# A change to a kernel

A Trainium2 kernel in Tile. Each change is traced through the code before it is run; then its result is given, and at the end why.

## The inputs

From the reference program:

~~~python
D_MODEL = 1024
BATCH = 1
SEQ = 512
DEPTH = 2
N_A_LAYERS = DEPTH // 2
N_B_LAYERS = DEPTH - N_A_LAYERS
D_FF = ((8 * D_MODEL // 3 + 255) // 256) * 256
N_FFN_PER_LAYER = 2
POOL_WINDOWS = (2, 4, 8, 16)
POOL_GROUPS = len(POOL_WINDOWS)
POOL_GROUP_DIM = D_MODEL // POOL_GROUPS
ATTN_GROUPS = ((128, 1), (512, 4), (2048, 16))
N_ATTN_GROUPS = len(ATTN_GROUPS)
HEAD_DIM = 64
HEADS_PER_GROUP = D_MODEL // (2 * HEAD_DIM)
QKV_WIDTH = N_ATTN_GROUPS * HEADS_PER_GROUP * HEAD_DIM
O_WIDTH = HEADS_PER_GROUP * HEAD_DIM
ROPE_THETA = 10000.0
N_NORMS_PER_LAYER = 6
RMS_EPS = 1e-6
NEG_BIG = -1e30
CTX_LEN = 256
GRID_W = 64
N_MIXERS = 4
GROUP_W = D_MODEL // N_MIXERS
D_MIX = GROUP_W * N_MIXERS
HG_DK = 64
HG_DV = 64
HG_HEADS = GROUP_W // HG_DV
HG_CHUNK = 64
GA_HEADS = GROUP_W // HEAD_DIM
GA_KV = GA_HEADS // 2
DF_V = 64
DF_QK = DF_V // 2
DF_HEADS = GROUP_W // DF_V
WN_HEADS = GROUP_W // HEAD_DIM
WN_KV = WN_HEADS // 2
WINDOW = 128
Q_BLOCK = 128
LN_EPS = 1e-5
def setup_inputs(seed=0):
    out = dict(first_inputs(seed))
    for name, value in second_inputs(seed + 1).items():
        if name != "x":
            out[name + "_2"] = value
    return out
def setup_inputs(seed=0):
    import zlib
    import numpy as np
    out = dict(_drawn_inputs(seed))
    spreads = {}
    factors = {'ctx_2': 8.0,
     'c_ctx_2': 4.564,
     'b_ada_2': 7.286,
     'hg_lb_logits_2': 8.0,
     'hg_norm_g_2': 8.0,
     'ga_q_norm_g_2': 8.0,
     'ga_k_norm_g_2': 8.0,
     'df_lambda_2': 8.0,
     'df_subln_g_2': 8.0,
     'wn_sink_2': 8.0}
    for name, (base, spread) in spreads.items():
        noise = np.random.default_rng([zlib.crc32(name.encode()), seed]).standard_normal(out[name].shape)
        drawn = base * np.exp(spread * noise) if base else spread * noise
        out[name] = __import__('jax').numpy.asarray(drawn.astype(out[name].dtype))
    for name, factor in factors.items():
        out[name] = (out[name] * factor).astype(out[name].dtype)
    return out
~~~

## The kernel

This version passes the check below. Parts that the changes do not touch are left out, as marked.

~~~python
import copy
import itertools
import math
from contextlib import ExitStack, contextmanager
import numpy as np
import concourse.bass as bass
import concourse.tile as tile
from concourse import mybir
F32 = mybir.dt.float32
F32R = mybir.dt.float32r
I32 = mybir.dt.int32
AF = mybir.ActivationFunctionType
# ... lines 13 to 15 left out
P = 128
S = 512
D = 1024
NK = D // P
DFF = 2816
NF = DFF // P
NT = S // P
DEPTH = 2
SCHED = "P0 a R g G2 G0 ss D Q Q D D Q D Q sss R D D Q Q Q Q D D R b P1 D D Q Q Q Q D D R Q D Q D D Q sss Q D R w G4 N G6"
# ... lines 25 to 30 stand in the diff
WINDOWS = (2, 4, 8, 16)
def f32(a):
    return a.bitcast(F32)
def constants():
    c = {}
    c["ident"] = np.eye(P, dtype=np.float32)
    c["mean"] = np.full((P, P), 1.0 / D, np.float32)
# ... lines 38 to 48 left out
    c["invc"] = inv.reshape(P, 64)
    freq = np.float32(10000.0) ** (-np.arange(0, 64, 2, dtype=np.float32) / np.float32(64))
    c["freq"] = np.broadcast_to(freq.astype(np.float32), (P, 32)).copy()
    t = np.arange(S)
    for dim in (64, 32):
# ... lines 54 to 59 left out
        put = lambda a: np.ascontiguousarray(a.reshape(NT, P, dim).transpose(1, 0, 2)).reshape(P, NT * dim)
# ... lines 61 to 72 left out
    c["diag"] = (s64 == t64).astype(np.float32)
    reset = np.ones((P, S), np.float32)
# ... lines 75 to 77 left out
class Kernel:
    def __init__(self, ctx, tc, I, C, out):
        self.ctx, self.tc, self.nc, self.I, self.C, self.out = ctx, tc, tc.nc, I, C, out
        e = ctx.enter_context
# ... lines 82 to 87 stand in the diff
        st = ExitStack()
        return st, st.enter_context(self.tc.tile_pool(name=name, bufs=1, space=PSUM, reuse_waits="tile"))
    def pg(self):
        return self.ps.tile([P, 2, 512], F32, tag="s", bufs=2, name=self.name("pg"))
    def bank(self):
        return self.ps.tile([P, 512], F32, tag="s", bufs=4, name=self.name("bank"))
    def pm(self, dt=F32):
        return self.ps.tile([P, 512], dt, tag="m", bufs=self.mbufs, name=self.name("pm"))
    def pv(self):
        return self.ps.tile([P, 512], F32, tag="v", bufs=1, name=self.name("pv"))
    def pn(self):
        return self.ps.tile([P, 512], F32, tag="n", bufs=1, name=self.name("pn"))
    def const(self, k, dt=F32, pool=None):
        a = self.C[k]
        t = (pool or self.cpool).tile(list(a.shape), dt, name="c_" + k, tag="c_" + k)
        self.nc.sync.dma_start(t, a)
        return t
    def columns(self, rows_list, pool=None, ps=None):
        nc = self.nc
        tot = sum(r.shape[0] for r in rows_list)
# ... lines 108 to 110 left out
        for r in rows_list:
            nc.sync.dma_start(t[o:o + r.shape[0], :], r)
            o += r.shape[0]
        ps = self.pm() if ps is None else ps
        nc.tensor.transpose(ps[:, :tot], t, self.ident[:tot, :tot])
        c = pool.tile([P, tot], F32, name=self.name("cols"), tag=self.name("colst"))
        nc.vector.tensor_copy(c, ps[:, :tot])
        return c
    def raw(self, parts, shape):
        t = self.wpool.tile(shape, F32, tag="wr", bufs=self.wbufs[0], name=self.name("wr"))
# ... lines 121 to 137 stand in the diff
            for k in range(a, b):
                self.mm3(out, (h[:, k - a, :], l[:, k - a, :]), xs[k], k == ks[0][0], k == ks[-1][1] - 1)
    def mm3(self, out, w, x, first, last):
# ... lines 141 to 147 stand in the diff
        e = self.c1.enter_context
        self.dp = e(tc.tile_pool(name="d", bufs=1, space=bass.MemoryType.DRAM, reuse_waits="tile"))
        self.hp = e(tc.tile_pool(name="h", bufs=1, reuse_waits="tile"))
        self.wpool = e(tc.tile_pool(name="w", bufs=1, reuse_waits="tile"))
        self.xp = e(tc.tile_pool(name="x", bufs=1, reuse_waits="tile"))
        self.cb = ExitStack()
        e = self.cb.enter_context
        self.fp = e(tc.tile_pool(name="f", bufs=1, reuse_waits="tile"))
        self.k1 = e(tc.tile_pool(name="c1", bufs=1, reuse_waits="tile"))
        self.pp = e(tc.tile_pool(name="p", bufs=1, reuse_waits="tile"))
        self.tp = e(tc.tile_pool(name="t", bufs=1, reuse_waits="tile"))
        self.psx, self.ps = self.psum("ps1")
        self.mbufs = 1
    def close1(self):
        self.cb.close()
        self.psx.close()
# ... lines 164 to 176 stand in the diff
        half = self.k1.tile([P, 96], F32, name="half")
        nc.vector.tensor_scalar(half, cols[:, :96], 0.5, None, ALU.mult)
        self.hgain = lambda l, n, k: half[:, (l * 6 + n) * NK + k:(l * 6 + n) * NK + k + 1]
        self.eps = self.cpool.tile([P, 1], F32, name="eps")
        nc.vector.memset(self.eps, RMS_EPS)
        self.lneps = self.cpool.tile([P, 1], F32, name="lneps")
# ... lines 183 to 199 stand in the diff
        nc = self.nc
        xh = self.xp.tile([P, S], F32R, tag=f"xh{k}", bufs=1, name=self.name("xh"))
# ... lines 202 to 207 stand in the diff
        ps = self.pm()
        n = 2 * NT if both else NT
# ... lines 210 to 227 stand in the diff
        nc.scalar.activation(R, ps, AF.Copy)
        return r, R
    def squares(self, tiles):
        nc = self.nc
        acc = None
        for k, t in enumerate(tiles):
            sq = self.tmp("sq", 2)
            nc.scalar.activation(sq, t, AF.Square)
            if acc is None:
                acc = sq
            elif k < NK - 1:
                nw = self.tmp("acc", 2)
                nc.gpsimd.tensor_tensor(nw, acc, sq, ALU.add)
                acc = nw
            else:
# ... lines 243 to 249 stand in the diff
            nc.vector.tensor_tensor(t, f[k], R, ALU.mult)
            nc.vector.scalar_tensor_tensor(self.h[k], t, gain(k), self.h[k], ALU.mult, ALU.add)
            if nextgain is not None:
                xs.append(self.operand(nextgain, k))
            else:
                xs.append(after(self.h[k], k))
        if nextgain is None:
# ... lines 257 to 262 stand in the diff
        elif k < NK - 1:
            nw = self.tmp("acc", 2)
            self.nc.vector.tensor_tensor(nw, self._acc, sq, ALU.add)
            self._acc = nw
        else:
            return self._acc, sq
    def ffn(self, xs, R, Wg, Wu, Wd):
# ... lines 270 to 272 left out
        facc = [None] * NK
        gu = self._gu(xs, R, Wg, Wu)
        done = 0
        stats = None
        for r, ks in enumerate(rounds):
# ... lines 278 to 280 left out
            for f in range(NK):
                out = self.bank()
                self.dot(out, Wd, f * P, self._ptiles, ks)
                if r == 0:
                    facc[f] = self.fp.tile([P, S], F32, tag=f"facc{f}", bufs=1, name=self.name("facc"))
                    nc.scalar.activation(facc[f], out, AF.Copy)
                else:
                    nc.vector.tensor_tensor(facc[f], out, facc[f], ALU.add)
                if r == len(rounds) - 1:
# ... lines 290 to 295 stand in the diff
        for f in range(NF):
            slot = [self.bank(), self.bank()]
            if f == 0:
                first = slot
                continue
            if f == 1:
                for a, b in ks:
                    for g in range(2):
                        for n, W in enumerate((Wg, Wu)):
                            h, l = self.chunk(W, a, b, g * P)
# ... lines 306 to 308 left out
            else:
                for n, W in enumerate((Wg, Wu)):
# ... lines 311 to 313 left out
    def _act(self, f, slot, R):
        nc = self.nc
        a, t, b = self.tmp("a", 3), self.tmp("a", 3), self.tmp("b")
# ... lines 317 to 322 left out
    def ptile(self, tag):
        return self.pp.tile([P, S], F32, tag=tag, bufs=7, name=self.name(tag))
    def split_p(self, src):
        nc = self.nc
        ph = self.pp.tile([P, S], F32R, tag="ph", bufs=7, name=self.name("ph"))
        pl = self.pp.tile([P, S], F32R, tag="pl", bufs=7, name=self.name("pl"))
# ... lines 329 to 335 stand in the diff
        for a, b in ks:
            for f in range(4):
                h, l = self.chunk(W, a, b, f * P)
                for k in range(a, b):
                    self.mm3(outs[f], (h[:, k - a, :], l[:, k - a, :]), xs[k], k == 0, k == n - 1)
        for f in range(4):
            evac(f, outs[f])
        for f in range(4, NK):
# ... lines 344 to 349 stand in the diff
        def ev_u(f, out):
            g = f // 2
            w = WINDOWS[g]
            u = self.tmp("b", 2, n=S + 16)
# ... lines 354 to 356 left out
            while sh < w:
                lo += sh
                nw = self.tmp("a", 3, n=S + 16)
                nc.vector.tensor_tensor(nw[:, lo:], cur[:, lo:], cur[:, lo - sh:S + 16 - sh], ALU.add)
                cur, sh = nw, sh * 2
            p = self.tmp("t")
            nc.vector.scalar_tensor_tensor(p, cur[:, 16:], 1.0 / w, u[:, 16:], ALU.mult, ALU.subtract)
            nc.vector.tensor_tensor(p[:, :16], cur[:, 16:32], self.invc[:, 16 * g:16 * g + 16], ALU.mult)
            nc.vector.tensor_tensor(p[:, :16], p[:, :16], u[:, 16:32], ALU.subtract)
            pt[f] = self.split_p(p)
        self.gemm_a(I["pool_w_in"][0], xs, ev_u)
        wg = I["pool_w_group"][0].rearrange("g (k p) c -> p (g k) c", p=P)
        ys = []
        for f in range(NK):
            g, j = f // 2, f % 2
            if j == 0:
                w = self.split_w(self.raw([((slice(None),) * 3, wg[:, 2 * g:2 * g + 2])], [P, 2, 256]))
            out = self.bank()
            for k in range(2):
                self.mm3(out, [a[:, k, j * P:(j + 1) * P] for a in w], pt[2 * g + k], k == 0, k == 1)
            yh = self.xp.tile([P, S], F32R, tag=f"xh{f}", bufs=1, name=self.name("yh"))
            yl = self.xp.tile([P, S], F32R, tag=f"xl{f}", bufs=1, name=self.name("yl"))
# ... lines 379 to 384 stand in the diff
        facc = []
        stats = []
        def ev(f, out):
            if len(ys) == NK:
                t = self.fp.tile([P, S], F32, tag=f"facc{f}", bufs=1, name=self.name("facc"))
            else:
                t = self.ptile(("ph", "pl")[f // 4])
            nc.vector.tensor_copy(t, out)
            facc.append(t)
# ... lines 394 to 400 stand in the diff
        freq = self.const("freq", pool=self.k1)
        pi = self.k1.tile([P, NT], I32, name="pos_i")
        nc.sync.dma_start(pi, self.I["positions"].rearrange("o (j p) -> p (o j)", p=P), allow_slow_non_contiguous=True)
        pos = self.k1.tile([P, NT], F32, name="pos_f")
        nc.vector.tensor_copy(pos, pi)
        ang = self.k1.tile([P, NT, 32], F32, name="ang")
        nc.vector.tensor_tensor(ang, pos[:, :, None].broadcast_to([P, NT, 32]), freq[:, None, :].broadcast_to([P, NT, 32]), ALU.mult)
        c1, c2 = 6.28125, 0.0019350051879882812
        c3 = 2 * math.pi - c1 - c2
        tabs = []
        for nm, turn in (("sin", 0.0), ("cos", 0.25)):
            t = self.tmp("a", 3, n=128).rearrange("p (j c) -> p j c", j=NT)
            nc.vector.tensor_scalar(t, ang, 1 / (2 * math.pi), turn, ALU.mult, ALU.add)
            ni = self.tmp("b", 2, I32, n=128).rearrange("p (j c) -> p j c", j=NT)
            nc.vector.tensor_copy(ni, t)
            n = self.tmp("a", 3, n=128).rearrange("p (j c) -> p j c", j=NT)
            nc.vector.tensor_copy(n, ni)
            r = self.tmp("t", 2, n=128).rearrange("p (j c) -> p j c", j=NT)
            nc.vector.scalar_tensor_tensor(r, n, -c1, ang, ALU.mult, ALU.add)
            nc.vector.scalar_tensor_tensor(r, n, -c2, r, ALU.mult, ALU.add)
            nc.vector.scalar_tensor_tensor(r, n, -c3, r, ALU.mult, ALU.add)
            if turn:
                nc.vector.tensor_scalar(r, r, turn * 2 * math.pi, None, ALU.add)
            nc.vector.tensor_scalar(r, r, 3.1415925, -3.1415925, ALU.min, ALU.max)
            o = self.k1.tile([P, NT, 32], F32, name=nm)
            nc.scalar.activation(o, r, AF.Sin)
            tabs.append(o)
        self.sin1, self.cos1 = tabs
    def rope_tables(self, R, scale, tile):
        tabs = []
        for src in self.turns:
            t = tile()
            self.nc.vector.scalar_tensor_tensor(t, src, scale, R, ALU.mult, ALU.mult)
            tabs.append(t)
        return tabs
    def turn_tables(self, tabs):
        nc = self.nc
        self.turns = []
        for src, sign in zip(tabs, (-1.0, 1.0)):
            ps = self.bank()
            for j in range(NT):
                row = self.tmp("b", 2, n=P).rearrange("p (h u d) -> p h u d", h=2, u=2)
                for u in range(2):
                    nc.vector.tensor_scalar(row[:, :, u], src[:, j, None, :].broadcast_to([P, 2, 32]), 1.0 if u else sign, None, ALU.mult)
                nc.tensor.transpose(ps[:, j * P:(j + 1) * P], row.rearrange("p h u d -> p (h u d)"), self.ident)
            t = self.k1.tile([P, S], F32, name=self.name("turn"))
            nc.scalar.activation(t, ps, AF.Copy)
            self.turns.append(t)
        self.turns.reverse()
    def rotated(self, ps, tabs, g, out):
        nc = self.nc
        c, s = tabs
        t1, t2 = self.tmp("a", 3), self.tmp("b")
# ... lines 454 to 460 left out
    def qkv_chunk(self, W, k, c0, *where):
        return self.split_w(self.raw([((slice(None), g), W[k * P:(k + 1) * P, g * 512 + c0:g * 512 + c0 + P]) for g in range(3)], [P, 3, P]).rearrange("p g c -> p (g c)"), *where)
    def gemm_qkv(self, W, c0, xs):
        outs = [self.bank()[:, :384] for _ in range(NT)]
        for k in range(NK):
            h, l = self.qkv_chunk(W, k, c0)
            for j in range(NT):
                out = outs[j]
                xh, xl = (t[:, j * P:(j + 1) * P] for t in xs[k])
                mm = self.nc.tensor.matmul
                mm(out, xh, h, start=k == 0, stop=False)
                mm(out, xh, l, start=False, stop=False)
                mm(out, xl, h, start=False, stop=k == NK - 1)
        return outs
    def turned(self, rows, g):
        ps = self.pm()
        for j in range(NT):
            self.nc.tensor.transpose(ps[:, j * P:(j + 1) * P], rows[j][:, g * P:(g + 1) * P], self.ident)
# ... lines 479 to 481 left out
    def shared_kv(self, xs, Rc, R):
        nc, I = self.nc, self.I
        self.kT = self.dp.tile([12, P, S], F32, name="kT_d", tag="kT_d")
        self.vd = self.dp.tile([4, S, 3, P], F32, name="v_d", tag="v_d")
        tabs = None
        for hp in range(4):
            outs = [self.bank() for _ in range(3)]
            for a, b in ((0, 4), (4, NK)):
                for g in range(3):
                    h, l = self.chunk(I["w_k"], a, b, g * 512 + hp * P)
                    for k in range(a, b):
                        self.mm3(outs[g], (h[:, k - a, :], l[:, k - a, :]), xs[k], k == 0, k == NK - 1)
            if tabs is None:
                tabs = self.rope_tables(R, -0.125, lambda: self.ptile("ph"))
            for g in range(3):
                t = self.tmp("t", 2)
# ... lines 498 to 500 left out
            for j in range(NT):
                v = self.ptile("pl")[:, :384]
                nc.scalar.activation(v, outs[j], AF.Copy, scale=Rc[:, j:j + 1])
                nc.sync.dma_start(self.vd[hp, j * P:(j + 1) * P].rearrange("p g c -> p (g c)"), v)
    def queries(self, hp, xs, qT):
        W = self.I["attn_w_q"][0]
        if hp == 0:
            outs = [self.bank() for _ in range(3)]
            for a, b in ((0, 4), (4, NK)):
                for g in (1, 2, 0):
                    h, l = self.chunk(W, a, b, g * 512)
                    for k in range(a, b):
                        self.mm3(outs[g], (h[:, k - a, :], l[:, k - a, :]), xs[k], k == 0, k == NK - 1)
        for g in (1, 2, 0):
            if hp:
                out = self.bank()
                for a, b in ((0, 4), (4, NK)):
                    h, l = self.chunk(W, a, b, g * 512 + hp * P)
# ... lines 519 to 523 left out
            t = self.qp.tile([P, S], F32, tag="q", bufs=6, name=self.name("q"))
# ... lines 525 to 527 left out
    def attention1(self, xs, R):
        nc, I = self.nc, self.I
# ... lines 530 to 532 left out
        od = self.dp.tile([4, S, 2, 66], F32, name="o_d", tag="o_d")
        lim = self.const("lim1", pool=self.qp)
        minus = self.qp.tile([P, 2 * NT], F32, name="minus")
        nc.vector.tensor_scalar(minus, R, -1.0, None, ALU.mult)
        self.rq = R, minus
        def loads(hp):
            ks, vs = [], []
            for g in range(3):
                t = self.pp.tile([P, S], F32, tag="ph", bufs=7, name=self.name("kT"))
                nc.sync.dma_start(t, self.kT[g * 4 + hp])
                ks.append(t)
                t = self.pp.tile([P, 4, P], F32, tag="pl", bufs=7, name=self.name("v"))
                nc.sync.dma_start(t, self.vd[hp, :, g].rearrange("(j p) c -> p j c" if g == 0 else "(p j) c -> p j c", p=P))
                vs.append(t)
# ... lines 547 to 555 left out
        for hp in range(4):
# ... lines 557 to 561 left out
            o12 = self.tmp("a", 3, n=528).rearrange("p (r h c) -> p r h c", r=4, h=2)
# ... lines 563 to 569 left out
            oc = self.tmp("a", 3, n=528).rearrange("p (r h c) -> p r h c", r=4, h=2)
            nc.sync.dma_start(oc.rearrange("p j h c -> p j (h c)"), od[hp].rearrange("(j p) h c -> p j (h c)", p=P))
            if merge:
                ot.append(merge())
# ... lines 574 to 577 left out
            o0 = self.qp.tile([P, S], F32, tag="o0", bufs=2, name=self.name("o0")).rearrange("p (j h d) -> p j h d", j=4, h=2)
# ... lines 579 to 582 left out
        ot.append(merge())
# ... lines 584 to 586 left out
    def _unit12(self, x, qT, kv, lim, out, o12):
        ks, vs = kv
        jobs = []
        for h in range(2):
            rows = slice(64 * h, 64 * h + 64)
            bank = self.bank()
            parts = []
            for u in range(2):
                c = slice((x + u) * P, (x + u + 1) * P)
                for g in (1, 2):
                    self.nc.tensor.matmul(bank[:, 256 * u + 128 * g - 128:256 * u + 128 * g], qT[g][rows, c], ks[g][rows, c], start=True, stop=True)
                parts.append((256 * u, 256 * u + 256, 0, [vs[g][:, x + u] for g in (1, 2)], x + u, o12[:, x + u, h, 64:65], o12[:, x + u, h, 65:66]))
            jobs.append((h, bank, parts, o12[:, x:x + 2, h, 64], slice(NT + x, NT + x + 2)))
        self._weigh1(jobs, lim, out)
    def _unit0(self, x, qT, kv, lim, out, s0):
        ks, vs = kv
        jobs = []
        for h in range(2):
            rows = slice(64 * h, 64 * h + 64)
            bank = self.bank()
            parts = []
            for u in range(2):
                y = x + u
                a = 0 if y else P
                self.nc.tensor.matmul(bank[:, 256 * u + a:256 * u + 256], qT[0][rows, y * P:(y + 1) * P], ks[0][rows, y * P - P + a:y * P + P], start=True, stop=True)
                parts.append((256 * u + a, 256 * u + 256, a, [vs[0][:, b] for b in range(max(0, y - 1), y + 1)], y, s0[:, 0, y, h:h + 1], s0[:, 1, y, h:h + 1]))
            jobs.append((h, bank, parts, s0[:, 0, x:x + 2, h], slice(x, x + 2)))
        self._weigh1(jobs, lim, out)
    def _weigh1(self, jobs, lim, out):
        nc = self.nc
        r, minus = self.rq
        for h, bank, parts, nms, ts in jobs:
            p = self.tmp(("sq", "acc")[h], 2)
            for lo, hi, a, vs, y, nm, den in parts:
                nc.vector.tensor_tensor_reduce(p[:, lo:hi], bank[:, lo:hi], lim[:, a:], 1.0, -NEG, ALU.add, ALU.min, nm)
# ... lines 622 to 627 left out
            for b in range(a // P, 4):
                nc.tensor.transpose(ps[:, b * P:(b + 1) * P], p[:, b * P:(b + 1) * P], self.ident)
            t = self.tmp("t", 2)
# ... lines 631 to 634 left out
            for lo, hi, _, vs, y, _, _ in parts:
# ... lines 636 to 638 left out
    def _merge1(self, hp, s0, o0, oc):
        nc = self.nc
        tt = nc.vector.tensor_tensor
        n, d0, d12 = (self.qp.tile([P, 4, 2], F32, tag="mg", bufs=6, name=self.name("mg")) for _ in range(3))
# ... lines 643 to 648 left out
        for t in (w0, w12):
            tt(t, t, self.rq[0][:, :NT, None].broadcast_to([P, NT, 2]), ALU.mult)
# ... lines 651 to 657 left out
        bc = lambda t: t.rearrange("p j h -> p (j h)")[:, :, None].broadcast_to([P, 8, 64])
# ... lines 659 to 663 left out
        ps = self.turned([o0[:, j].rearrange("p h d -> p (h d)") for j in range(NT)], 0)
        oh = self.fp.tile([P, S], F32R, tag=f"facc{2 * hp}", bufs=1, name=self.name("oh"))
        ol = self.fp.tile([P, S], F32R, tag=f"facc{2 * hp + 1}", bufs=1, name=self.name("ol"))
        nc.scalar.activation(oh, ps, AF.Copy)
        tt(ol, ps, f32(oh), ALU.subtract)
        return oh, ol
# ... lines 670 to 692 stand in the diff
        self.setup2(True)
        self.lm = Mixer(self, NT, self.xp, self.tp)
        self.lm.consts(0, self.k2)
        f, st = self.ffn(xs, R, *W(1, 1))
        self.lm.xs, _ = self.post(f, st, lambda k: hg(1, 5, k), None, lambda t, k: self.lm.modulated(t, k, self.tmp("sq", 2)))
    def shared2(self):
        d = lambda n, shape: self.dp.tile(shape, F32, name=n, tag=n)
        self.mod = d("mod_d", [2, 2, 3 * D])
        self.xd = d("x_d", [NT, P, D])
        self.cxd = d("cx_d", [2, P, D])
# ... lines 703 to 706 left out
    def context(self, start):
        K = copy.copy(self)
        st = ExitStack()
        pool = lambda n, **k: st.enter_context(self.tc.tile_pool(name=n, bufs=1, **k, reuse_waits="tile"))
        K.ps = pool("psc", space=PSUM)
# ... lines 712 to 714 left out
        K.wpool = st.enter_context(right("cw"))
        K.wbufs = (2, 2, 2)
        K.k2 = st.enter_context(right("ck"))
        last = self.tc.cur_priority
        n = itertools.count()
        raw = K.raw
        def paced(*a):
            f = np.interp(next(n), *zip(*PACE))
            if f <= 1:
                self.tc.cur_priority = int(start + f * (last - start))
            return raw(*a)
        K.raw = paced
# ... lines 727 to 737 left out
        self.tc.cur_priority = max(last, self.tc.cur_priority)
        st.close()
    def ada_setup(self):
        nc, I = self.nc, self.I
# ... lines 742 to 750 left out
    def ada_chunk(self, l, c, n=2):
        nc, I = self.nc, self.I
        sl = slice(c * 512, (c + 1) * 512)
        t = lambda tag, dt=F32: self.adap.tile([P, 512], dt, name=self.name(tag), tag=tag, bufs=2)
        acc = [t(f"acc{s}") for s in range(n)]
        for k in range(NK):
            w = self.raw([((slice(None),) * 2, I["w_ada_2"][l, k * P:(k + 1) * P, sl])], [P, 512])
            for s in range(n):
                cs = self.cs[:, s * NK + k:s * NK + k + 1]
                if k == 0:
                    nc.vector.tensor_scalar(acc[s], w, cs, None, ALU.mult)
                else:
                    nc.vector.scalar_tensor_tensor(acc[s], w, cs, acc[s], ALU.mult, ALU.add)
        ps = self.pm()
        h, l_ = t("acch", F32R), t("accl", F32R)
        for s in range(n):
            nc.scalar.activation(h, acc[s], AF.Copy)
            nc.vector.tensor_tensor(l_, acc[s], f32(h), ALU.subtract)
# ... lines 769 to 771 left out
        nc.sync.dma_start(o[:n], I["b_ada_2"][l:l + 1, sl].broadcast_to([n, 512]))
# ... lines 773 to 776 left out
        self.c2 = ExitStack()
        e = self.c2.enter_context
        self.ps = e(tc.tile_pool(name="ps2", bufs=1, space=PSUM, reuse_waits="tile"))
        self.mbufs = 2
    def setup2(self, latent):
        nc, I = self.nc, self.I
        if latent:
            self.cos64 = self.const2("cos64", [P, NT, 64])
            self.sin64 = self.const2("sin64", [P, NT, 64])
            self.cos32 = self.const2("cos32", [P, NT, 32])
            self.sin32 = self.const2("sin32", [P, NT, 32])
            self.wmask = self.const2("wmask", [P, 640])
        self.hmask = self.const2("hmask", [P, 6, 64], I32)
        self.reset = self.const2("reset", [P, S if latent else 256])
        self.identr = self.k2.tile([P, P], F32R, name="identr")
        nc.scalar.activation(self.identr, self.ident, AF.Copy)
# ... lines 793 to 811 left out
    def const2(self, k, shape, dt=F32):
        t = self.k2.tile(shape, dt, name="c_" + k)
        flat = t if len(shape) == 2 else t.rearrange("p a b -> p (a b)")
        self.nc.sync.dma_start(flat, self.C[k][:, :flat.shape[-1]])
        return t
    def block2(self):
        nc, I = self.nc, self.I
# ... lines 819 to 822 left out
        def keep():
            for j in range(NT):
                for c in range(2):
                    ps = self.pm()
                    for k in range(4):
                        nc.tensor.transpose(ps[:, k * P:(k + 1) * P], h[4 * c + k][:, j * P:(j + 1) * P], self.ident)
# ... lines 829 to 832 left out
        ytiles = lambda: [self.hp.tile([P, S], F32, tag=f"h{k}", bufs=1, name=self.name("y")) for k in range(NK)]
        ys = ytiles()
# ... lines 835 to 841 left out
class Mixer:
    ctx = False
    def __init__(self, K, nt, xp, tp):
        self.K, self.nc, self.I = K, K.nc, K.I
        self.nt, self.T = nt, nt * P
        self.xp, self.tp = xp, tp
    def t(self, shape, tag, bufs, dt=F32, pool=None):
        return (pool or self.tp).tile(shape, dt, tag=tag, bufs=bufs, name=self.K.name(tag))
    def small(self, n, tag="sm"):
        return self.tp.tile([P, n], F32, tag=tag + str(n), bufs=4, name=self.K.name(tag))
    def rs_small(self, ssum, n, scale, eps, tag="rs"):
        nc = self.nc
        ms, y, t = (self.t([P, n], tag + str(n), 4) for _ in range(3))
# ... lines 855 to 859 left out
        for _ in range(3):
# ... lines 861 to 864 left out
    def split2(self, src, hl, scale=1.0):
        nc = self.nc
        nc.scalar.activation(hl[0], src, AF.Copy, scale=scale)
        if scale == 1.0:
            nc.vector.tensor_tensor(hl[1], src, f32(hl[0]), ALU.subtract)
        else:
            nc.vector.scalar_tensor_tensor(hl[1], src, scale, f32(hl[0]), ALU.mult, ALU.subtract)
        return hl
    def consts(self, l, kp):
        nc, I, K = self.nc, self.I, self.K
        self.l = l
        self.L = L = {}
        def bc(name, src, n):
            t = self.t([P, n], name, 1, pool=kp)
            nc.sync.dma_start(t, src.broadcast_to([P, n]))
# ... lines 880 to 887 left out
        nc.vector.tensor_scalar(L["sub"], L["sub"], 0.5 * (1.0 - lam_init), None, ALU.mult)
        nc.vector.tensor_scalar(L["hn"], L["hn"], 0.25, None, ALU.mult)
# ... lines 890 to 892 left out
        if not self.ctx:
            for nm, g in (("q", qn), ("k", kn)):
                c = self.t([P, NT, 64], "gc" + nm, 1, pool=kp)
                s = self.t([P, NT, 64], "gs" + nm, 1, pool=kp)
                nc.vector.tensor_tensor(c, K.cos64, g[:, None, :].broadcast_to([P, NT, 64]), ALU.mult)
                for a in range(4):
                    b = a ^ 1
                    nc.vector.tensor_tensor(s[:, :, 16 * a:16 * a + 16], K.sin64[:, :, 16 * a:16 * a + 16],
                                            g[:, None, 16 * b:16 * b + 16].broadcast_to([P, NT, 16]), ALU.mult)
                L["t" + nm] = (c, s)
        dl = bc("dl", I["df_lambda_2"][l:l + 1].rearrange("o a b -> o (a b)"), 128)
# ... lines 904 to 915 left out
        ps = K.pm()
# ... lines 917 to 932 left out
    def modulated(self, src, k, t=None):
        nc, L, T = self.nc, self.L, self.T
        xh = self.t([P, T], f"xh{k}", 1, F32R, self.xp)
        xl = self.t([P, T], f"xl{k}", 1, F32R, self.xp)
        t = self.t([P, T], "qb", 2) if t is None else t
        nc.scalar.activation(t, src, AF.Identity, bias=L["shift"](k), scale=L["scale"](k))
        return self.split2(t, (xh, xl))
    def operand(self, rows):
        self.xs = []
# ... lines 942 to 951 left out
    def proj_t(self, W, pieces, xs=None):
        K, nt = self.K, self.nt
        xs = xs or self.xs
        n = sum(w for _, w in pieces)
        slots = [K.pg() for _ in range((nt + 1) // 2)]
        outs = [slots[j // 2][:, j % 2, :n] for j in range(nt)]
        mm = self.nc.tensor.matmul
        kk = K.wcap // n
        for kc in range(0, NK, kk):
# ... lines 961 to 965 left out
            for j in range(nt):
                for k in range(kc, kc + kk):
                    xh, xl = (t[:, j * P:(j + 1) * P] for t in xs[k])
# ... lines 969 to 972 left out
    def rot(self, dst, src, cos, sin, nh, hd, tmp):
        nc = self.nc
        halves = lambda t: t.rearrange("p h (a u x) -> p h a u x", a=2, u=2)
# ... lines 976 to 1022 left out
    def gqa_heads(self, outs, norm, qs, ks):
# ... lines 1024 to 1029 left out
        if norm:
            ss = self.t([P, nt * nh], "ssq", 2)
# ... lines 1032 to 1036 left out
        for j in range(nt):
            src = heads(outs[j][:, :nh * 64])
            if norm or not ctx:
                wk = self.t([P, nh, 64], "qa", 2)
                tmp = self.t([P, nh, 64], "qb", 2)
# ... lines 1042 to 1058 left out
        R = self.t([P, 4, P], "R", 1 if self.ctx else 2, F32R)
        self.stack(R, src, d, q, scale)
        self.turn(R, 4, dst, j)
    def diff_heads(self, outs, qs, ks):
        for j in range(self.nt):
            src = outs[j].rearrange("p (h d) -> p h d", d=32)
            row = self.t([P, 8, 32], "qa", 2)
            tmp = self.t([P, 8, 32], "qb", 2)
# ... lines 1067 to 1103 left out
    def gqa(self, pv, i, qs, ks, v, ys, masked=False):
# ... lines 1105 to 1136 left out
        nc.vector.tensor_tensor(es, self.L["sink"], nms, ALU.add)
# ... lines 1138 to 1146 left out
    def gated(self, o, j, ys, gain=None):
        nc = self.nc
        n = len(ys)
        ps = self.K.pm()
# ... lines 1151 to 1160 left out
        ps = []
# ... lines 1162 to 1168 left out
        self.pv(ps[0], [v(b) for b in range(n // P)], pv)
# ... lines 1170 to 1179 left out
    def diff_norm(self, ob, ys):
        nc, nt = self.nc, self.nt
        ss = self.t([P, nt * 4], "ssd", 2)
# ... lines 1183 to 1191 left out
    def h(self, tag, bufs, shape=None):
        return self.t(shape or [P, self.T], tag, bufs, pool=self.hg)
# ... lines 1194 to 1214 left out
    def hg_pre(self, W, hp, full):
        nc, K, T = self.nc, self.K, self.T
        bank = lambda: K.pg()[:, 0, :T]
# ... lines 1218 to 1235 left out
    def hg_products(self, L, R):
        T = self.T
        ps = self.K.pn()
# ... lines 1239 to 1244 left out
    def hg_states(self, b, fk, v, init):
        nc, T = self.nc, self.T
        NC = T // 64
        out = []
        last = self.at(b, 63, (T - 63, 2), (64, NC))
# ... lines 1250 to 1256 left out
        for d in range(2):
# ... lines 1258 to 1273 left out
            order = range(NC) if d == 0 else range(NC - 1, -1, -1)
# ... lines 1275 to 1283 left out
    def hg_pair(self, hp, pre, v, init, ys):
        nc, L, T, nt = self.nc, self.L, self.T, self.nt
        NC = T // 64
# ... lines 1287 to 1301 left out
        ps = self.K.pn()
# ... lines 1303 to 1319 left out
        ss = self.h("ss", 2, [P, n])
# ... lines 1321 to 1323 left out
        ps = self.K.pn()
        for j in range(nt):
            nc.tensor.transpose(ps[:, j * P:(j + 1) * P], flat[:, 2 * j:2 * j + 2].rearrange("p a d -> p (a d)"), self.K.ident)
        nc.vector.scalar_tensor_tensor(ys[hp], ps[:, :T], L["hn"], ys[hp], ALU.mult, ALU.mult)
# ... lines 1328 to 1342 left out
        slot = self.K.pg()
# ... lines 1344 to 1356 left out
    def run(self, ys, resid, sink, following=None, first=None):
        K, l, nt = self.K, self.l, self.nt
        W = self.I["w_in_2"][l]
# ... lines 1360 to 1398 left out
        def gqa_setup(n, place):
            c0 = (1024, 2304)[n]
# ... lines 1401 to 1414 left out
        D, Q = diff_units(), gqa_units()
# ... lines 1416 to 1438 left out
        with K.tc.tile_pool(name=K.name("fin"), bufs=1, reuse_waits="tile") as pool:
# ... lines 1440 to 1451 left out
    def output(self, ys, resid, sink, pool):
        nc, I, K, l, nt, T = self.nc, self.I, self.K, self.l, self.nt, self.T
        mm = nc.tensor.matmul
        W = I["w_out_2"][l]
# ... lines 1456 to 1459 left out
        stats = [self.t([P, 2, 6], "bn", 4) for _ in range(nt)]
        zs = [[self.t([P, 512], f"z{c}{j}", 1, pool=pool) for j in range(nt)] for c in range(2)]
        xt = [[self.t([P, T], f"x{u}{k}", 1, F32R, self.xp) for u in "hl"] for k in range(NK)]
        def part(ks, j, out, w, first, last):
            for k in ks:
                xh, xl = (t[:, j * P:(j + 1) * P] for t in xt[k])
# ... lines 1466 to 1485 left out
        wl = []
        def late(j):
# ... lines 1488 to 1510 left out
            mean, var = mv[:, 0:1], mv[:, 1:2]
# ... lines 1512 to 1543 left out
class Context(Mixer):
# ... lines 1545 to 1555 left out
        nc, K, I = self.nc, self.K, self.I
        full = l == 0
        W = I["w_in_2"][l]
# ... lines 1559 to 1591 left out
        ys = [self.t([P, 256], "y", 2, pool=self.xp) for _ in range(n)]
# ... lines 1593 to 1662 left out
        ps = [self.softmax(flat[:, 256 * c:256 * c + 256], den[:, c % 2, c // 2:c // 2 + 1], nms[:, c:c + 1], known=True) for c in range(4)]
# ... lines 1664 to 1681 left out
        ps = [self.softmax(flat[:, 256 * h:256 * h + 256], den[:, h:h + 1], nms[:, h:h + 1], known=True) for h in range(4)]
# ... lines 1683 to 1686 left out
    def finish(self):
        nc, I, K, l = self.nc, self.I, self.K, self.l
# ... lines 1689 to 1698 left out
        stats = [self.t([P, 2, 6], "bn", 2) for _ in range(2)]
# ... lines 1700 to 1751 left out
        return nc.dram_tensor(name, a.shape, _mybir.dt.from_np(a.dtype), kind="ExternalInput").ap()
    I = {name: give(f"in_{name}_dram", inputs[name]) for name in _INS}
# ... lines 1754 to 1759 left out
~~~

## The check

Each version is built for the chip and then run in the instruction-level simulator with its race detector on. The run must end, and the outputs must be finite and agree with the reference within bounds. A version can fail by a data race, a semaphore race, a deadlock, NaN or inf, wrong values, a read of memory that it has not written, or a refusal by the build. The simulator fills memory that was never written with NaN and refuses most reads of bytes that still belong to an earlier tile. Tile gives a tile its slot at its first write; tiles of one tag take their slots in the order in which the code first writes them, while other ready work may be reordered; a deadlock over slots is found when the kernel is built.

## Change 1, to the kernel above

~~~diff
--- before.py
+++ after.py
@@ -25,6 +25,7 @@
 W_PLACE = 0
 PACE = ((0, 0), (25, 0.251), (50, 0.412), (150, 0.71), (229, 1))
 OUT_STEPS = (0, 2, 1, 0, 1, 1, 1, 1, 2, 2, 0, 0, 2, 1, 0, 2, 9)
+IDLE = (4, 2, 8)
 RMS_EPS = 1e-6
 LN_EPS = 1e-5
 NEG = -1e30
@@ -82,6 +83,7 @@
         self.cpool = e(tc.tile_pool(name="const", bufs=1, reuse_waits="tile"))
         self.count = itertools.count()
         self.wcap, self.wbufs = 512, (4, 3, 3)
+        self.ready, self.coming = {}, []
     def name(self, s):
         return f"{s}_{next(self.count)}"
     def psum(self, name):
@@ -121,17 +123,37 @@
         for sl, src in parts:
             self.nc.sync.dma_start(t[sl], src)
         return t
-    def split_w(self, src, pool=None, bufs=None):
+    def split_w(self, src, home=None):
         shape = list(src.shape)
-        pool = pool or self.wpool
-        h = pool.tile(shape, F32R, tag="wh", bufs=bufs or self.wbufs[1], name=self.name("wh"))
-        l = pool.tile(shape, F32R, tag="wl", bufs=bufs or self.wbufs[2], name=self.name("wl"))
+        if home in (None, "w"):
+            h = self.wpool.tile(shape, F32R, tag="wh", bufs=self.wbufs[1], name=self.name("wh"))
+            l = self.wpool.tile(shape, F32R, tag="wl", bufs=self.wbufs[2], name=self.name("wl"))
+        else:
+            if home == "p":
+                h, l = (self.pp.tile([P, S], F32R, tag=t, bufs=7, name=self.name("wh")) for t in ("ph", "pl"))
+            else:
+                h, l = self.tmp("a", 3, F32R), self.tmp("b", 2, F32R)
+            h, l = (t.rearrange("p (k c) -> p k c", k=shape[1]) for t in (h, l))
         self.nc.scalar.activation(h, src, AF.Copy)
         self.nc.vector.tensor_tensor(l, src, f32(h), ALU.subtract)
         return h, l
-    def chunk(self, W, k0, k1, c0, n=P):
+    def chunk(self, W, k0, k1, c0, n=P, home=None):
+        key = W.tensor.name, W.offset, k0, k1, c0, n
+        if key in self.ready:
+            return self.ready.pop(key)
         src = W[k0 * P:k1 * P, c0:c0 + n].rearrange("(k p) c -> p k c", p=P)
-        return self.split_w(self.raw([((slice(None),) * 3, src)], [P, k1 - k0, n]))
+        hl = self.split_w(self.raw([((slice(None),) * 3, src)], [P, k1 - k0, n]), home=home)
+        if home:
+            self.ready[key] = hl
+        return hl
+    def ahead(self, homes, *chunks):
+        self.coming = list(zip(homes, chunks))
+    def bring(self, n):
+        for _ in range(min(n, len(self.coming))):
+            home, c = self.coming.pop(0)
+            self.chunk(*c, home=home)
+    def ffn_chunks(self, Wg, Wu, Wd):
+        return [(W, a, b, g * P) for a, b in ((0, 4), (4, 8)) for g in range(2) for W in (Wg, Wu)]
     def dot(self, out, W, c0, xs, ks):
         for a, b in ks:
             h, l = self.chunk(W, a, b, c0)
@@ -141,7 +163,7 @@
         mm = self.nc.tensor.matmul
         mm(out, w[0], x[0], start=first, stop=False)
         mm(out, w[0], x[1], start=False, stop=False)
-        mm(out, w[1], x[0], start=False, stop=last)
+        self.last_mm = mm(out, w[1], x[0], start=False, stop=last)
     def open1(self):
         tc = self.tc
         self.c1 = ExitStack()
@@ -164,13 +186,14 @@
     def setup1(self):
         nc, I = self.nc, self.I
         self.ident = self.const("ident")
-        self.mean = self.const("mean")
-        self.diag = self.const("diag")
-        self.invc = self.const("invc", pool=self.k1)
+        xs = [[self.fp.tile([P, 512], F32, tag=f"facc{4 * c + j}", bufs=1, name=self.name("xr")) for j in range(NT)] for c in range(2)]
+        load = lambda c: [nc.sync.dma_start(xs[c][j], I["x"][0, j * P:(j + 1) * P, c * 512:(c + 1) * 512]) for j in range(NT)]
+        load(0)
         rows = [I["norm_gain"].rearrange("l n (k p) -> (l n k) p", p=P),
                 I["pool_scale"].rearrange("l (k p) -> (l k) p", p=P),
                 I["kv_norm_gain"].rearrange("(k p) -> k p", p=P)]
         cols = self.columns(rows, ps=self.bank())
+        load(1)
         self.gain = lambda l, n, k: cols[:, (l * 6 + n) * NK + k:(l * 6 + n) * NK + k + 1]
         self.pscale = lambda k: cols[:, 96 + k:97 + k]
         self.kvgain = lambda k: cols[:, 104 + k:105 + k]
@@ -183,17 +206,15 @@
         nc.vector.memset(self.lneps, LN_EPS)
         self.h = []
         for c in range(2):
-            xs = []
-            for j in range(NT):
-                xs.append(self.raw([((slice(None),) * 2, I["x"][0, j * P:(j + 1) * P, c * 512:(c + 1) * 512])], [P, 512]))
             for k in range(4):
                 ps = self.bank()
                 for j in range(NT):
-                    nc.tensor.transpose(ps[:, j * P:(j + 1) * P], xs[j][:, k * P:(k + 1) * P], self.ident)
+                    nc.tensor.transpose(ps[:, j * P:(j + 1) * P], xs[c][j][:, k * P:(k + 1) * P], self.ident)
                 k_ = 4 * c + k
                 t = self.hp.tile([P, S], F32, tag=f"h{k_}", bufs=1, name=f"h{k_}")
                 nc.vector.tensor_copy(t, ps)
                 self.h.append(t)
+        self.mean = self.const("mean")
     def tmp(self, tag, bufs=2, dt=F32, n=S):
         return self.tp.tile([P, n], dt, tag=tag, bufs=bufs, name=self.name(tag))
     def operand(self, gain, k):
@@ -202,6 +223,7 @@
         xl = self.xp.tile([P, S], F32R, tag=f"xl{k}", bufs=1, name=self.name("xl"))
         nc.scalar.activation(xh, self.h[k], AF.Copy, scale=gain(k))
         nc.vector.scalar_tensor_tensor(xl, self.h[k], gain(k), f32(xh), ALU.mult, ALU.subtract)
+        self.last = xh, xl
         return xh, xl
     def rstd_col(self, acc, last, both=False):
         nc = self.nc
@@ -210,18 +232,21 @@
         for t in (acc, last):
             cols = [t[:, j * P:(j + 1) * P] for j in range(NT)] + [t.rearrange("p (a r) -> p r a", r=4)[:, j] for j in range(n - NT)]
             for j, c in enumerate(cols):
-                nc.tensor.matmul(ps[:, j:j + 1], c, self.mean[:, 0:1], start=t is acc and j == 0, stop=t is last and j == n - 1)
+                self.last_stat = nc.tensor.matmul(ps[:, j:j + 1], c, self.mean[:, 0:1], start=t is acc and j == 0, stop=t is last and j == n - 1)
         sd = self.tmp("sd", 2, n=n)
         nc.scalar.activation(sd, ps[:, :n], AF.Sqrt, bias=self.eps)
         r = self.tmp("Rc%d" % n, 4, n=n)
         nc.vector.reciprocal(r, sd)
         return r
-    def rstd(self, acc, last, copy=True):
-        nc = self.nc
+    def rstd(self, acc, last, copy=True, idle=(0, 0, 0)):
+        nc = self.nc
+        self.idle_work(idle[0], self.last_mm if idle[0] else None)
         r = self.rstd_col(acc, last)
+        self.idle_work(idle[1], self.last_stat)
         ps = self.pm()
         for j in range(NT):
-            nc.tensor.matmul(ps[:, j * P:(j + 1) * P], r[:, j:j + 1].broadcast_to([P, P]), self.ident, start=True, stop=True)
+            i = nc.tensor.matmul(ps[:, j * P:(j + 1) * P], r[:, j:j + 1].broadcast_to([P, P]), self.ident, start=True, stop=True)
+        self.idle_work(idle[2], i)
         if not copy:
             return r, ps
         R = self.tmp("R", 1)
@@ -243,7 +268,7 @@
                 return acc, sq
     def post(self, f, stats, gain, nextgain, after=None, columns=False):
         nc = self.nc
-        _, R = self.rstd(*stats, copy=False)
+        _, R = self.rstd(*stats, copy=False, idle=IDLE)
         xs = []
         for k in range(NK):
             t = self.tmp("t", 2)
@@ -257,6 +282,15 @@
             return xs, None
         sq = self.squares(self.h)
         return xs, self.rstd_col(*sq, both=True) if columns else self.rstd(*sq)
+    def idle_work(self, n, after):
+        if not n:
+            return
+        out = self.bank()
+        h, l = self.last
+        info = mybir.DependencyInfo(mybir.DependencyClass.NoSync, mybir.DependencyReason.DATA)
+        for _ in range(n):
+            i = self.nc.tensor.matmul(out, h[:, :P], l, start=True, stop=True)
+            self.tc.add_manual_dep(i.ins, after.ins.name, info, reason="order")
     def stat_step(self, k, sq):
         if k == 0:
             self._acc = sq
@@ -290,6 +324,8 @@
                     sq = self.tmp("sq", 2)
                     nc.scalar.activation(sq, facc[f], AF.Square)
                     stats = self.stat_step(f, sq)
+                    if f:
+                        self.bring(1)
         return facc, stats
     def _gu(self, xs, R, Wg, Wu):
         ks = [(0, 4), (4, 8)]
@@ -329,7 +365,7 @@
         nc.scalar.activation(ph, src, AF.Copy)
         nc.vector.tensor_tensor(pl, src, f32(ph), ALU.subtract)
         return ph, pl
-    def gemm_a(self, W, xs, evac):
+    def gemm_a(self, W, xs, evac, last=False):
         n = len(xs)
         ks = [(a, min(n, a + 4)) for a in range(0, n, 4)]
         outs = [self.bank() for _ in range(4)]
@@ -344,6 +380,8 @@
             out = self.bank()
             self.dot(out, W, f * P, xs, ks)
             evac(f, out)
+            if last:
+                self.bring(2)
     def pool_mixer(self, xs, R):
         nc, I = self.nc, self.I
         pt = {}
@@ -379,6 +417,7 @@
             nc.scalar.activation(yh, out, AF.Copy, scale=self.pscale(f))
             nc.vector.scalar_tensor_tensor(yl, out, self.pscale(f), f32(yh), ALU.mult, ALU.subtract)
             ys.append((yh, yl))
+        self.last = ys[-1]
         return self.mix_out(I["pool_w_out"][0], ys)
     def mix_out(self, W, ys):
         nc = self.nc
@@ -394,7 +433,7 @@
             sq = self.tmp("sq", 2)
             nc.scalar.activation(sq, t, AF.Square)
             stats.append(self.stat_step(f, sq))
-        self.gemm_a(W, ys, ev)
+        self.gemm_a(W, ys, ev, True)
         return facc, stats[-1]
     def rope1(self):
         nc = self.nc
@@ -670,23 +709,31 @@
     def block1(self):
         I = self.I
         g, hg = self.gain, self.hgain
-        self.rope1()
         xs = [self.operand(lambda k: g(0, 0, k), k) for k in range(NK)]
         _, R = self.rstd(*self.squares(self.h))
+        self.diag = self.const("diag")
+        self.invc = self.const("invc", pool=self.k1)
+        self.rope1()
         W = lambda l, n: (I["ffn_w_gate"][l, n], I["ffn_w_up"][l, n], I["ffn_w_down"][l, n])
         start = self.tc.cur_priority
+        halves = ((0, 4), (4, 8))
+        self.ahead("wwwpptt", *[(I["pool_w_in"][0], a, b, n * P) for a, b in halves for n in range(4)])
         f, st = self.ffn(xs, R, *W(0, 0))
         self.turn_tables((self.sin1, self.cos1))
         xs, (_, R) = self.post(f, st, lambda k: hg(0, 1, k), lambda k: g(0, 2, k))
+        self.ahead("wwwppppp", *self.ffn_chunks(*W(0, 1)))
         f, st = self.pool_mixer(xs, R)
         xs, (_, R) = self.post(f, st, lambda k: g(0, 3, k), lambda k: g(0, 4, k))
+        self.ahead("wwwppt", *[(I["w_k"], a, b, n * 512) for a, b in halves for n in range(3)])
         f, st = self.ffn(xs, R, *W(0, 1))
         xs, (Rc, R) = self.post(f, st, lambda k: hg(0, 5, k), self.kvgain)
         self.shared_kv(xs, Rc, R)
         xs = [self.operand(lambda k: g(1, 0, k), k) for k in range(NK)]
+        self.ahead("wwwppt", *[(I["attn_w_q"][0], a, b, n * 512) for a, b in halves for n in range(3)])
         f, st = self.ffn(xs, R, *W(1, 0))
         xs, R = self.post(f, st, lambda k: hg(1, 1, k), lambda k: g(1, 2, k), columns=True)
         self.context(start)
+        self.ahead("wwwppptt", *self.ffn_chunks(*W(1, 1)))
         f, st = self.attention1(xs, R)
         xs, (_, R) = self.post(f, st, lambda k: g(1, 3, k), lambda k: g(1, 4, k))
         self.k2 = self.c1.enter_context(self.tc.tile_pool(name="c2", bufs=1, side="right", reuse_waits="tile"))
~~~

### Trace

1. The diff, hunk by hunk.
 - `IDLE = (4, 2, 8)` and `self.ready, self.coming = {}, []`: new constant and state.
 - `split_w(src, home=None)`: homes "w" (tags wh/wl of `wpool`), "p" (tags ph/pl, 7 slots each), "t" (tags a, 3 slots, and b, 2 slots).
 - `chunk` gains a key and a `ready` store; `ahead`, `bring` and `ffn_chunks` are new.
 - `mm3` keeps `self.last_mm`; `rstd_col` keeps `self.last_stat`; `operand` and `pool_mixer` keep `self.last`.
 - `setup1`: x goes into tags facc0 to facc7 instead of `wr`; `mean` is loaded at the end; `diag` and `invc` move to `block1`.
 - `rstd(..., idle)` and `idle_work`: matmuls into an extra `bank()` (tag s), with manual NoSync dependencies.
 - `ffn`: `if f: self.bring(1)` in the last round. `gemm_a(..., last)`: `bring(2)` for f = 4 to 7.
 - `block1`: `rope1` moves later; six `ahead` calls are added.

2. `setup1`. `xs[c][j]` covers tags `facc{4 * c + j}`, eight tiles of [P, 512] F32, the shape that `ffn` gives the same tags. Each is written by `load(c)` before the transposes that read it. `ffn` later writes facc tiles after those transposes, an ordinary slot reuse. `self.mean` is first read by `rstd_col`, which `block1` reaches after `setup1`. `invc` is read in `ev_u` and is loaded before the first `ffn`. `rope1` produces `sin1` and `cos1` before `turn_tables`. No printed reader precedes its writer.

3. `idle_work`. The operands are `h[:, :P]`, an F32R [128, 128] stationary operand, and `l`, F32R [128, 512]; the output is one [P, 512] F32 bank. The Trainium skill's PSUM page allows one bank (512 fp32) per matmul, so this fits. Each matmul is its own start/stop group and nothing reads the result, so overwriting is harmless. The bank comes from the same tag s as every other output, so Tile places it in a slot of its own. `self.last` is set by the last `operand` before the first `post`. With idle (0, 0, 0) the function returns at `if not n`. In `post`, `last_mm` exists because `ffn` has run. The dependency points from an earlier instruction to a later one, so by itself it closes no cycle.

4. Key and shape of prefetched chunks. `pool_w_in[0]` is fetched with (a, b, n * P), n = 0 to 3, and `gemm_a` asks `chunk(W, a, b, f * P)` with f = 0 to 3 over (0,4), (4,8): the same keys and order. Homes p and t rearrange 512 columns as k=4, c=128, equal to [P, 4, 128]. The values match.

5. How long does a prefetched chunk hold its slot? For the first `ahead`, "wwwpptt" pairs with seven chunks, and `home, c = self.coming.pop(0)` takes them from the front. In the last round of `ffn`:
 - f=0: `self.dot(out, Wd, 0, ...)` takes wh/wl slots and releases them after its matmuls; no bring.
 - f=1: dot, then bring → home w, one wh and one wl slot held.
 - f=2: dot with two free slots, then bring → two held.
 - f=3: dot with one free slot, then bring → three held.
 - f=4: `self.dot(out, Wd, 4 * P, ...)` calls `chunk` with `home=None`, so `split_w` takes `self.wpool.tile(shape, F32R, tag="wh", bufs=self.wbufs[1], ...)`.
 The slot count is `self.wcap, self.wbufs = 512, (4, 3, 3)`: three for wh, three for wl. None is free.

6. Can one of the three be released before f=4's dot? Their last readers are the `mm3` calls of `gemm_a(I["pool_w_in"][0], xs, ev_u)`. Those need `xs`, built in `post` by `operand(nextgain, k)` from `self.h[k]`, which needs `t = f[k] * R`. R comes from `rstd(*stats)`, and the stats are complete only at f=7: `stat_step` returns `self._acc, sq` for k = NK - 1. So the readers wait for dots f=4 to f=7, and those dots wait for a slot held for the readers. That is a cycle.

7. Could reordering break it? f=4's wh tile is written after the third prefetched tile in the code, and tiles of one tag get their first write in code order. If the scheduler delays the third prefetch, the f=4 chunk is delayed with it. Once that prefetch's `activation(h, src)` has its slot, only two others exist and both hold prefetched chunks. A key hit in `ready` cannot rescue f=4, since the stored keys name `pool_w_in`, not Wd. The left-out lines of `ffn` define the rounds; f=4's dot needs at least one chunk whatever `ks` is.

8. Does the wr tag matter? `raw` has 4 slots and each is released after the two split reads, so it adds nothing.

9. The t homes: "tt" would hold both slots of tag b (`self.tmp("b", 2, F32R)`) until `gemm_a`. `turn_tables` runs between, with `row = self.tmp("b", 2, n=P)`, and its transposes write a `bank()` of tag s that precedes `gemm_a`'s `outs` in code order. So `outs` cannot be written before `ps`, `ps` waits for `row`, and `row` waits for b. This is a second cycle of the same kind.

10. `gemm_a` with `last=True` and "wwwppppp": f=4 brings w, w; f=5's dot has one slot, then brings w, p; f=6's dot finds wh full, while the held chunks wait for the next `ffn`, which needs the stats of f=7. The same cycle again.

11. Other refusals: hidden callers might pass extra positional arguments to `split_w` through `qkv_chunk(..., *where)`; the printed caller `gemm_qkv` passes none, so nothing printed shows a refusal.

12. Ranking. The cycle over tags wh/wl in the first `ffn` holds on every schedule and comes first; the b-tag cycle and the `gemm_a` cycle follow. Slot deadlocks are found when the kernel is built, so no values are produced. The forecast is a deadlock: three prefetched chunks fill the three wh slots that the remaining down-projection chunks need.

Verdict before the run: it deadlocks (chance of passing: 4 in 100).

### Result

The version deadlocked.

~~~text
DeadlockException: Deadlock detected!
Tile wh_703_3095 (needed by I-3097, InstActivation from kernel.py::137) is waiting for a slot of tag 'wh' of pool 'w' (bufs=3); all of that tag's slots are held by wh_675_3010, wh_687_3049, wh_699_3088.
Tile wr_722_3164 (needed by I-3165, InstDMACopy from kernel.py::124) is waiting for a slot of tag 'wr' of pool 'w' (bufs=4); all of that tag's slots are held by wr_702_3093, wr_705_3108, wr_714_3132, wr_717_3147.
Tile hn_5933_25635 (needed by I-25636, InstDMACopy from kernel.py::933) is waiting for a slot of tag 'hn' of pool 'c2' (bufs=1); all of that tag's slots are held by hn_4237_17882.
Tile sub_5934_25638 (needed by I-25639, InstDMACopy from kernel.py::933) is waiting for a slot of tag 'sub' of pool 'c2' (bufs=1); all of that tag's slots are held by sub_4238_17885.
Tile sink_5935_25643 (needed by I-25644, InstDMACopy from kernel.py::926) is waiting for a slot of tag 'sink' of pool 'c2' (bufs=1); all of that tag's slots are held by sink_4239_17890.
Tile dl_5941_25661 (needed by I-25662, InstDMACopy from kernel.py::926) is waiting for a slot of tag 'dl' of pool 'c2' (bufs=1); all of that tag's slots are held by dl_4248_17917.
Tile gcq_5937_25647 (needed by I-25649, InstTensorTensor from kernel.py::944) is waiting for a slot of tag 'gcq' of pool 'c2' (bufs=1); all of that tag's slots are held by gcq_4241_17894.
Tile gsq_5938_25648 (needed by I-25650, InstTensorTensor from kernel.py::947) is waiting for a slot of tag 'gsq' of pool 'c2' (bufs=1); all of that tag's slots are held by gsq_4242_17895.
Tile gck_5939_25654 (needed by I-25656, InstTensorTensor from kernel.py::944) is waiting for a slot of tag 'gck' of pool 'c2' (bufs=1); all of that tag's slots are held by gck_4243_17901.
Tile gsk_5940_25655 (needed by I-25657, InstTensorTensor from kernel.py::947) is waiting for a slot of tag 'gsk' of pool 'c2' (bufs=1); all of that tag's slots are held by gsk_4244_17902.
[cut]
~~~

## Trying a fix

Steps 5 and 6 found it: wh_675, wh_687 and wh_699 are the "w" chunks brought at f=1 to 3, and wh_703 is the first chunk of the f=4 dot. Step 10 gives its twin in gemm_a, step 9 the tag b cycle. The cut message names further waits.

~~~diff
--- before.py
+++ after.py
@@ -151,5 +151,5 @@
     def bring(self, n):
         for _ in range(min(n, len(self.coming))):
-            home, c = self.coming.pop(0)
+            home, c = self.coming.pop()
             self.chunk(*c, home=home)
     def ffn_chunks(self, Wg, Wu, Wd):
@@ -325,5 +325,5 @@
                     nc.scalar.activation(sq, facc[f], AF.Square)
                     stats = self.stat_step(f, sq)
-                    if f:
+                    if f >= NK - len(self.coming):
                         self.bring(1)
         return facc, stats
@@ -720,8 +720,8 @@
         self.ahead("wwwpptt", *[(I["pool_w_in"][0], a, b, n * P) for a, b in halves for n in range(4)])
         f, st = self.ffn(xs, R, *W(0, 0))
-        self.turn_tables((self.sin1, self.cos1))
         xs, (_, R) = self.post(f, st, lambda k: hg(0, 1, k), lambda k: g(0, 2, k))
         self.ahead("wwwppppp", *self.ffn_chunks(*W(0, 1)))
         f, st = self.pool_mixer(xs, R)
+        self.turn_tables((self.sin1, self.cos1))
         xs, (_, R) = self.post(f, st, lambda k: g(0, 3, k), lambda k: g(0, 4, k))
         self.ahead("wwwppt", *[(I["w_k"], a, b, n * 512) for a, b in halves for n in range(3)])
~~~

The w homes now come last: at f=5, 6 and 7 in ffn, for lists of six as well as seven, and at f=6 and 7 in gemm_a. Every dot finds a free wh and wl slot. turn_tables runs while no prefetch holds tag b. No slot or tile is added. The p homes need two free ph and pl slots beside the last round's tiles, likely so; the untested idle matmuls are the larger risk. Chance of passing: 72 in 100.

The patched version passed the check.

The pass bears out the forecast: the build now orders every instruction and the outputs agree, though the patched version was not run on a chip. The patch cures the fault and keeps every prefetch. That two `ph` and `pl` slots are free in the last round of `ffn` rested on the left-out lines that define the rounds; in `gemm_a` the lists have five and three p homes, which the try did not count. The pass shows that the slots suffice. It gives up fetching the first-needed chunks first, and lists of six start at f=2. The `turn_tables` hunk was not tested alone. Shortening each "www" to "ww" would mend only the `wh` and `wl` cycles; the tag b cycle of step 9 would still need a cure of its own, such as the `turn_tables` move. That was not run.

## Why change 1 failed

Two rules decide it: a slot is held until its tile's last reader, as the holders in the message show, and tiles of one tag are first written in code order, as stated under The check. Before the change no chunk outlived its phase: in the printed callers each was read by the matmuls that directly followed its split, so its `wh` and `wl` slots waited for no work that needed a later chunk.

On a chip. The build stops while the instructions are being ordered, so no program exists and nothing reaches a chip.

The trace in hindsight. Steps 5 to 7 decided it. Two steps hold a false sentence. Step 1: "six `ahead` calls are added"; the diff adds five. Step 3: the bank comes from "the same tag s as every other output"; the matmuls of `rstd` and `rstd_col` write `pm()`, whose tag is m. Neither bears on the deadlock.

The cycles of steps 9 and 10 were not seen in a run, since the build stopped at the first, but both follow from the code. The patched version has neither: `turn_tables` now runs after `pool_mixer`, when the "tt" chunks have been consumed, and in `gemm_a` the last "w" homes are filled after the f=7 `dot`. Step 7 left the rounds open because their lines are left out; the name spacing of 12 between holders fits two chunks per `dot`. Step 11 rested on unseen callers.

To carry over. When a change prefetches tiles into a tag that the current phase still uses, count the slots held until the next phase against that tag's `bufs`, and check whether the prefetched tiles' readers depend on work that still needs a slot.
